# A change to a kernel

A Trainium2 kernel in raw Bass. Each change is traced through the code before it is run; then its result is given, and at the end why.

## The inputs

From the reference program:

~~~python
D_MODEL = 1024
BATCH = 1
SEQ = 256
DEPTH = 2
CHUNK = 64
Q_BLOCK = 128
NORM_EPS = 1e-6
NEG_INF = -1e30
N_EVEN = (DEPTH + 1) // 2
N_ODD = DEPTH // 2
RWKV_HEAD_DIM = 64
RWKV_WIDTH = D_MODEL // 2
RWKV_HEADS = RWKV_WIDTH // RWKV_HEAD_DIM
DECAY_LORA = 64
ICLR_LORA = 64
GATE_LORA = 160
RWKV_GN_EPS = 1e-5 * RWKV_HEAD_DIM
RWKV_SPLITS = (RWKV_WIDTH, 2 * RWKV_WIDTH, 3 * RWKV_WIDTH,
               3 * RWKV_WIDTH + DECAY_LORA, 3 * RWKV_WIDTH + DECAY_LORA + ICLR_LORA)
RWKV_COLS = 3 * RWKV_WIDTH + DECAY_LORA + ICLR_LORA + GATE_LORA
S5_WIDTH = D_MODEL - RWKV_WIDTH
S5_GROUP = 16
S5_GROUPS = S5_WIDTH // S5_GROUP
S5_STATE = 64
S5_DT_MIN = 1e-3
S5_DT_MAX = 1e-1
IN_COLS = RWKV_COLS + S5_WIDTH
MIX_WIDTH = RWKV_WIDTH + S5_WIDTH
DIFF_HEAD_DIM = 64
DIFF_V_DIM = 2 * DIFF_HEAD_DIM
DIFF_HEADS = D_MODEL // DIFF_V_DIM
DIFF_WIDTH = DIFF_HEADS * DIFF_V_DIM
MEM_LEN = 256
MEM_HEADS = 4
MEM_HEAD_DIM = D_MODEL // MEM_HEADS
D_FF = 2816
N_EXPERTS = 8
TOP_K = 2
def setup_inputs(seed=0):
    out = dict(first_inputs(seed))
    for name, value in second_inputs(seed + 1).items():
        if name != "x":
            out[name + "_2"] = value
    return out
def setup_inputs(seed=0):
    import zlib
    import numpy as np
    out = dict(_drawn_inputs(seed))
    spreads = {}
    factors = {'norm_xattn': 4.277,
     'norm_mem': 3.4,
     'xa_q_gain': 3.645,
     'xa_k_gain': 3.684,
     'rw_k_k': 7.463,
     's5_lam_re': 200.0,
     's5_b_glu': 2.719,
     'da_lam_q1': 25.817,
     'q_norm_2': 3.664,
     'conv_b_2': 5.832,
     'da_q_gain': 4.366,
     'da_k_gain': 4.727,
     'da_lam_k2': 4.632,
     'da_sub_gain': 4.121,
     'moe_b_router': 16.68}
    for name, (base, spread) in spreads.items():
        noise = np.random.default_rng([zlib.crc32(name.encode()), seed]).standard_normal(out[name].shape)
        drawn = base * np.exp(spread * noise) if base else spread * noise
        out[name] = jnp.asarray(drawn.astype(out[name].dtype))
    for name, factor in factors.items():
        out[name] = (out[name] * factor).astype(out[name].dtype)
    return out
~~~

## The kernel

This version passes the check below. Parts that the changes do not touch are left out, as marked.

~~~python
from contextlib import ExitStack
import numpy as np
import concourse.bass as bass
from concourse import mybir
F32 = mybir.dt.float32
F32R = mybir.dt.float32r
ALU = mybir.AluOpType
ACT = mybir.ActivationFunctionType
AX_X = mybir.AxisListType.X
P = 128
T = 256
TT = T // P
D = 1024
DT = D // P
EPS = 1e-6
# ... lines 16 to 30 left out
def const_arrays():
# ... lines 32 to 34 left out
    c["ident"] = np.eye(P, dtype=f)
# ... lines 36 to 43 left out
    c["upto"] = np.concatenate([(i[:, None] <= i[None, :]).astype(f), np.ones((P, P), f)], 1)
# ... lines 45 to 63 left out
    cos, sin = np.ones((96, T), f), np.zeros((96, T), f)
# ... lines 65 to 80 left out
        self.sem, self.base, self.total = sem, 0, 0
    def tick(self, n=1):
        self.total += n
        return n
    def at(self, n):
        return self.base + n
class Chunk:
    def __init__(self, slot, use, src, dst, pos):
        self.slot, self.use, self.src, self.dst, self.pos = slot, use, src, dst, pos
        self.release = None
def build(nc, ins, out, stop):
    with ExitStack() as ctx:
# ... lines 93 to 95 left out
        def sig(name):
            if name not in signals:
                signals[name] = Signal(ctx.enter_context(nc.semaphore(name)))
            return signals[name]
# ... lines 100 to 105 left out
        ident = sb("ident", P)
        ones = sb("ones", P)
# ... lines 108 to 111 left out
        misc = sb("misc", 16)
        both = ctx.enter_context(nc.psum_tensor("bank01", [P, 2, 512], F32))
        bank = [both[:, 0], both[:, 1]]
        next_two = ctx.enter_context(nc.psum_tensor("bank23", [P, 2, 512], F32))
        bank += [next_two[:, 0], next_two[:, 1]]
        bank += [ctx.enter_context(nc.psum_tensor(f"bank{i}", [P, 512], F32)) for i in range(4, 8)]
        EPS_COL, ZERO_COL, GN_COL, RS_COL, NLAM, ONE_COL, HALFPI = range(7)
        used = [0]
        def take(*shape):
            n = int(np.prod(shape))
            v = scratch[:, used[0]:used[0] + n]
            used[0] += n
            assert used[0] <= SCRATCH, used[0]
            names = " ".join(f"a{k}" for k in range(len(shape)))
            if len(shape) == 1:
                return v
            return v.rearrange(f"p ({names}) -> p {names}", **{f"a{k}": shape[k] for k in range(len(shape))})
# ... lines 129 to 141 left out
        block = ctx.enter_context(nc.Block())
# ... lines 143 to 147 left out
                def _(eng):
                    eng.drain().then_inc(fence.sem, 1)
                    eng.wait_ge(fence.sem, n)
# ... lines 151 to 179 left out
        def three(pe, dst, l, r, first, last_):
            pe.matmul(dst, l[0], r[0], start=first, stop=False, skip_group_check=True)
            pe.matmul(dst, l[0], r[1], start=False, stop=False, skip_group_check=True)
            return pe.matmul(dst, l[1], r[0], start=False, stop=last_, skip_group_check=True)
        def side_by_side(pe, b, l, x, k, first, last_):
            pe.matmul(b[:, :].rearrange("p (i t) -> p i t", i=2), l[0], x[:, 0:2, k], start=first, stop=False, skip_group_check=True)
            return pe.matmul(b[:, 0:T], l[1], x[:, 0, k], start=False, stop=last_, skip_group_check=True)
        def ordered(eng, s, ins_):
            ins_.then_inc(s.sem, s.tick())
            eng.wait_ge(s.sem, s.total)
        act_own, dve_own = sig("act_own"), sig("dve_own")
        def stay_on(pe, b, count):
            for _ in range(count):
                pe.matmul(bank[b][:, 0:P], ones[:], ones[:], start=True, stop=True)
        COLS = {}
        loads = []
        at = [0]
# ... lines 197 to 230 left out
        at[0] = 2 * P
# ... lines 232 to 303 left out
        x_hi, x_lo, x_squared, x_gathered = sig("x_hi"), sig("x_lo"), sig("x_squared"), sig("x_gathered")
# ... lines 305 to 313 left out
        def join_halves(dve, out, b):
            ordered(dve, dve_own, sum_of_halves(dve, out, b))
# ... lines 316 to 349 left out
        def gather_squares(count=DT):
            flow["x_hi"], flow["x_lo"], flow["gathered"] = x_hi.base, x_lo.base, x_gathered.base + count - 1
            @block.gpsimd
            def _(pool):
                for n in range(1, count):
                    pool.wait_ge(x_squared.sem, x_squared.at(n + 1))
                    if n > 1:
                        pool.wait_ge(x_gathered.sem, x_gathered.at(n - 1))
                    pool.tensor_tensor(x_sum, x_sum, x_sq[:, n % 2], ALU.add).then_inc(x_gathered.sem, x_gathered.tick())
# ... lines 359 to 361 left out
        def carry_square(act, n):
            if n >= 3:
                act.wait_ge(x_gathered.sem, x_gathered.at(n - 2))
# ... lines 365 to 371 left out
        def sum_x(pe, full=True, rows=False):
            pe.wait_ge(x_gathered.sem, flow["gathered"])
            if full:
                mm = pe.matmul(bank[7][:, 0:T], ones[:], x_sum, start=True, stop=True)
            for t in range(TT if rows else 0):
                mm = pe.matmul(bank[7][:, T + 2 * t:T + 2 * t + 2], x_sum[:, t * P:(t + 1) * P], ones[:, 0:2], start=True,
                               stop=True)
            mm.then_inc(x_summed.sem, x_summed.tick())
        def root_x(act, full=True, rows=False, load=False):
# ... lines 381 to 388 left out
            for log, src, _ in ends:
                i_ = act.activation(log, src, ACT.Ln, scale=1.0 / D, bias=misc[:, EPS_COL:EPS_COL + 1])
# ... lines 391 to 410 left out
            def _(pe):
                if begun:
                    banks = [begun[1]] + [next_bank(pe) for _ in range(3)]
                    weights.need(pe, c0 + 1)
                    out_share(pe, c0, 0, banks[0], (EARLY,), ready)
                    for n in (1, 3):
                        out_share(pe, c0, n, banks[n], range(EARLY + 1), ready)
                    for n in (0, 1, 3):
                        out_share(pe, c0, n, banks[n], range(EARLY + 1, DT - 1), ready)
                    for n, ks in ((0, (DT - 1,)), (1, (DT - 1,)), (2, range(DT)), (3, (DT - 1,))):
                        marks.append(out_share(pe, c0, n, banks[n], ks, ready))
                for n in range(len(marks), DT):
                    marks.append(tile3(pe, c0 + n // 2, n % 2 * P, o_parts, ready if n == 0 else None))
            @block.vector
            def _(dve):
                for n in range(DT):
                    dve.wait_ge(tiles_done.sem, marks[n])
                    dve.tensor_tensor(h[:, n], bank[(first + n) % 4][:, 0:T], h[:, n], ALU.add)\
                       .then_inc(evicted.sem, evicted.tick())
                    if n:
                        carry_lo(dve, n - 1, gain, plain)
                    if n % 2 == 0 and n:
                        weights.lower(dve, c0 + n // 2 - 1 + SPLITS)
                carry_lo(dve, DT - 1, gain, plain)
                weights.lower(dve, c0 + 3 + SPLITS)
            @block.scalar
            def _(act):
                for n in range(DT):
                    act.wait_ge(evicted.sem, first + n + 1)
                    carry_hi(act, n, gain, plain)
                    carry_square(act, n)
                    if n == 0 and early is not None:
                        early(act)
                    if n % 2:
                        weights.upper(act, c0 + n // 2 + SPLITS)
# ... lines 446 to 448 left out
            def _(dve):
                for b in range(4):
                    dve.wait_ge(tiles_done.sem, made[b])
                    dve.tensor_tensor(h[:, 2 * b:2 * b + 2], banks[b][:, :].rearrange("p (a b) -> p a b", a=2),
                                      h[:, 2 * b:2 * b + 2], ALU.add).then_inc(h_new.sem, h_new.tick())
                    if b < 3 and used_up[b] is not None:
                        weights.lower(dve, used_up[b])
                    for q in range(2):
                        carry_lo(dve, 2 * b + q, gain, False)
                weights.lower(dve, used_up[3])
            @block.scalar
            def _(act):
                for b in range(4):
                    if b < 3 and used_up[b] is not None:
                        weights.upper(act, used_up[b])
                    act.wait_ge(h_new.sem, h_new.at(b + 1))
                    for q in range(2):
                        carry_hi(act, 2 * b + q, gain, False)
                    for q in range(2):
                        carry_square(act, 2 * b + q)
                weights.upper(act, used_up[3])
            gather_squares()
        def tiles_of(chunks, widths=None):
            return [(c, a, min(P, c.dst.shape[2] - a)) for c in chunks for a in range(0, c.dst.shape[2], P)]
        EARLY = 5
        def attend(items, last, on=None, meanwhile=None, left=None):
            rebase()
            mark = used[0]
            C = len(items[0]["comps"])
            D_, S_ = (3, 4) if C == 1 else (2, 3)
# ... lines 479 to 484 stand in the diff
            o_squared, o_summed, o_rooted, o_normed = (sig(n) for n in ("squared", "summed", "rooted", "normed"))
            o_hi, o_lo = sig("parts_hi"), sig("parts_lo")
            N = len(items)
            tail = 0 if on is None else 6
            tiles_before = tile_no[0]
            def head(i, lag):
                hd, odd = divmod(i - lag, 2)
                return hd if on is not None and not odd and 0 <= hd < N // 2 else None
            def scores(i):
                return bank[i % S_][:, 0:C * T].rearrange("p (a b) -> p a b", a=C)
            @block.tensor
            def _(pe):
                for i in range(N + 3 + tail):
# ... lines 498 to 500 left out
                    if i < N:
                        nk = items[i]["nk"]
                        if "ready" in items[i]:
                            pe.wait_ge(*items[i]["ready"])
                        if i >= S_:
                            pe.wait_ge(soft_in.sem, soft_in.at(C * (i - S_ + 1)))
                        for c in range(C):
                            prods = items[i]["comps"][c][0]
                            for n, (l, r) in enumerate(prods):
                                mm = pe.matmul(scores(i)[:, c, 0:nk], l, r, start=n == 0, stop=n == len(prods) - 1)
                        mm.then_inc(scored.sem, scored.tick())
                    if 2 <= i < N + 2:
# ... lines 513 to 516 left out
                        for kt in range(items[j]["nk"] // P):
                            mm = pe.transpose(bank[4 + j % 2][:, kt * P:(kt + 1) * P],
                                              p[:, j % 4, 0, kt * P:(kt + 1) * P], ident[:])
                        mm.then_inc(turned.sem, turned.tick())
                    if 3 <= i < N + 3:
                        j = i - 3
                        kts = items[j]["nk"] // P
                        pe.wait_ge(moved.sem, moved.at(j + 1))
                        if on is None and j >= 2:
                            pe.wait_ge(stored.sem, stored.at(j - 1))
                        if on is not None and j >= 4 and j % 2 == 0:
                            pe.wait_ge(stored.sem, stored.at(j // 2 - 1))
                        base, rows, vals, _ = items[j]["out"]
                        b, at_ = (bank[6 + j % 2], 0) if on is None else (bank[6 + j // 2 % 2], j % 2 * P)
                        for m, val in enumerate(vals):
                            for kt in range(kts):
                                mm = pe.matmul(b[base:base + rows, at_ + m * P:at_ + (m + 1) * P], val(kt),
                                               pt[:, j % 3, kt], start=kt == 0, stop=kt == kts - 1)
                        mm.then_inc(mixed.sem, mixed.tick())
# ... lines 536 to 545 stand in the diff
                    if i < N:
                        nk = items[i]["nk"]
                        dve.wait_ge(scored.sem, scored.at(i + 1))
                        for c in range(C):
                            if i >= D_:
                                dve.wait_ge(raised.sem, raised.at(C * (i - D_) + c + 1))
                            dve.tensor_tensor_reduce(out=shifted[:, i % D_, c, 0:nk], in0=scores(i)[:, c, 0:nk],
                                                     in1=items[i]["comps"][c][1], scale=-items[i]["scale"],
                                                     scalar=3e38, op0=ALU.add, op1=ALU.min,
                                                     accum_out=small[:, i % 4, 4 * c:4 * c + 1])\
                               .then_inc(soft_in.sem, soft_in.tick())
                    if 1 <= i <= N:
                        j = i - 1
# ... lines 559 to 573 stand in the diff
                        weights.lower(dve, left)
                    if on is not None and 4 <= i < N + 4 and i % 2:
                        hd = (i - 4) // 2
                        dve.wait_ge(mixed.sem, mixed.at(2 * hd + 2))
                        dve.tensor_copy(on[:, hd % 4], bank[6 + hd % 2][:, 0:T]).then_inc(stored.sem, stored.tick())
                    if on is None and 4 <= i < N + 4:
                        j = i - 4
                        base, rows, vals, dst = items[j]["out"]
                        dve.wait_ge(mixed.sem, mixed.at(j + 1))
                        src = bank[6 + j % 2][base:base + rows, 0:len(vals) * P].rearrange("p (a b) -> p a b", b=P)
                        ordered(dve, dve_own, dve.tensor_copy(dst[0], src))
                        dve.tensor_tensor(dst[1], src, dst[0].bitcast(F32), ALU.subtract).then_inc(stored.sem, stored.tick())
                    hd = head(i, 8)
                    if hd is not None:
                        dve.wait_ge(o_rooted.sem, o_rooted.at(hd + 1))
                        dve.scalar_tensor_tensor(out=on[:, hd % 4], in0=on[:, hd % 4], scalar=misc[:, 8:9], in1=o_root,
                                                 op0=ALU.mult, op1=ALU.mult).then_inc(o_normed.sem, o_normed.tick())
                    hd = head(i, 9)
                    if hd is not None:
                        dve.wait_ge(o_hi.sem, o_hi.at(hd + 1))
                        dve.tensor_tensor(o_parts[:, 1, hd], on[:, hd % 4], o_parts[:, 0, hd].bitcast(F32), ALU.subtract)\
                           .then_inc(o_lo.sem, o_lo.tick())
                weights.lower(dve, last)
            @block.scalar
            def _(act):
                for i in range(N + 2 + tail):
                    if i < N:
                        nk = items[i]["nk"]
                        for c in range(C):
# ... lines 603 to 608 stand in the diff
                    if 2 <= i < N + 2:
                        j = i - 2
                        nk = items[j]["nk"]
                        act.wait_ge(turned.sem, turned.at(j + 1))
                        if j >= 3:
                            act.wait_ge(mixed.sem, mixed.at(j - 2))
                        act.activation(pt[:, j % 3, 0:nk // P],
                                       bank[4 + j % 2][:, 0:nk].rearrange("p (a b) -> p a b", b=P),
                                       ACT.Copy).then_inc(moved.sem, moved.tick())
                    hd = head(i, 6)
                    if hd is not None:
                        act.wait_ge(stored.sem, stored.at(hd + 1))
                        act.activation(o_sq[:, hd % 2], on[:, hd % 4], ACT.Square).then_inc(o_squared.sem, o_squared.tick())
                    hd = head(i, 8)
                    if hd is not None:
                        act.wait_ge(o_normed.sem, o_normed.at(hd + 1))
                        act.activation(o_parts[:, 0, hd], on[:, hd % 4], ACT.Copy).then_inc(o_hi.sem, o_hi.tick())
                    hd = head(i, 7)
# ... lines 627 to 633 stand in the diff
            return (stored.sem, stored.base) if on is None else (o_lo.sem, o_lo.base)
        def cross_attention(l, plan_, memory=None):
            rebase()
            release(2 * DT * T if memory else 0)
            q, no_bias = take(DT, T), take(T)
            if memory:
                k, v = memory
            else:
                k, v = take(DT, T), take(TT, D)
                xm = take_parts("memory_parts", 2, DT, T)
            if memory:
# ... lines 645 to 668 left out
            def _(pool):
                pool.memset(no_bias, 0.0).then_inc(cleared.sem, cleared.tick())
            @block.tensor
            def _(pe):
                def sums(g):
                    pe.wait_ge(squared.sem, squared.at(2 * g + 2))
                    for i in range(2):
                        mm = pe.matmul(bank[4 + g % 4][:, 0:T], ones[:], sq[:, (2 * g + i) % 8], start=i == 0, stop=i == 1)
# ... lines 677 to 703 left out
            def _(act):
                def roots(g):
# ... lines 706 to 710 left out
                    ordered(act, act_own, act.activation(log, bank[4 + g % 4][:, 0:T], ACT.Ln, scale=1.0 / 256,
                                                         bias=misc[:, EPS_COL:EPS_COL + 1]))
# ... lines 713 to 779 left out
            items = []
            for hd in range(4):
                for qt in range(TT):
                    qs = slice(qt * P, (qt + 1) * P)
                    items.append({
                        "nk": T, "scale": 256 ** -0.5, "ready": (normed.sem, normed.at(2 * (hd + (0 if memory else 4)) + 2)),
# ... lines 786 to 789 left out
            stored = attend(items, chunk_of(N - 1) + SPLITS, left=chunk_of(N - 3) + SPLITS if memory else None)
            release(0)
            return lambda k_: (stored[0], stored[1] + 2 * (k_ // 2) + 2)
        def up_and_down(xp, acts, c0, free, ready, after=None, wide=False, begin=None, emptied=None,
                        by_token=None, halves_from=None):
# ... lines 795 to 897 left out
        def swiglu(plan_, gain_next):
# ... lines 899 to 913 left out
            def _(act):
                act.wait_ge(sig("bias_boarded").sem, 16)
                act.dma_start(board_rows, board[None].to_broadcast([P, 6, 384]))\
# ... lines 917 to 932 left out
            def _(pool):
                for i in range(0, FT, 2):
                    for j in (i, i + 1):
                        pool.wait_ge(gated.sem, gated.at(j + 1))
                        if j >= 2:
                            pool.wait_ge(multiplied.sem, multiplied.at(j - 1))
                        pool.tensor_tensor(sgr[:, j % 2], sg[:, j % 2], x_root, ALU.mult)\
                            .then_inc(widened.sem, widened.tick())
                    for j in (i, i + 1):
                        rest_of_act(pool, j, prod, acts)
# ... lines 943 to 973 left out
            def _(act):
                act.dma_start(dst, ins[name]).then_inc(s_.sem, s_.tick(16))
        def diff_mixer(plan_):
            rebase()
            release(0)
            q, kz, v, bias = take(DT, T), take(DT, 2, T), take(TT, D), take(DT, T)
            distance, on, lam = take(T), take(4, T), take(8)
# ... lines 981 to 990 left out
            def _(pool):
                pool.memset(kz, 0.0).then_inc(cleared.sem, cleared.tick())
                pool.wait_ge(consts_in.sem, consts_in.at(16))
                for hd in range(DT):
                    pool.tensor_scalar(bias[:, hd], distance, -8.0 * 2.0 ** (-8.0 * (hd + 1) / DT), None, ALU.mult)\
                        .then_inc(cleared.sem, cleared.tick())
# ... lines 997 to 1001 left out
            def _(pe):
                marks.extend(together3(pe, [(chunk_of(n), n % 2 * P) for n in range(3)], x_parts, ready))
                for n in range(2, N):
# ... lines 1005 to 1014 left out
                    if n == LAM_AT:
                        pe.wait_ge(lam_ready.sem, lam_ready.at(2))
                        pe.matmul(bank[6][:, 0:2], ones[:], lam[:, 0:2], start=True, stop=True)\
# ... lines 1018 to 1028 left out
            def _(act):
                root_x(act, rows=True, load=True)
                for n in range(N):
# ... lines 1032 to 1043 left out
                    if u is not None:
# ... lines 1045 to 1047 left out
                        ordered(act, act_own, act.activation(log[:, u % 2], bank[4 + u % 2][:, :], ACT.Ln, scale=1.0 / 64,
                                                             bias=misc[:, EPS_COL:EPS_COL + 1]))
# ... lines 1050 to 1054 left out
            def _(dve):
# ... lines 1056 to 1058 left out
                dve.tensor_scalar(misc[:, 8:9], colv("da_sub_gain"), 1.0 - LAMBDA_INIT, None, ALU.mult)
# ... lines 1060 to 1076 left out
                for n in range(N):
# ... lines 1078 to 1091 left out
                    if n == LAM_AT + 4:
                        dve.wait_ge(lam_ready.sem, lam_ready.at(3))
                        ordered(dve, dve_own, dve.tensor_tensor(lam[:, 4:5], lam[:, 3:4], lam[:, 2:3], ALU.subtract))
                        dve.tensor_scalar(misc[:, NLAM:NLAM + 1], lam[:, 4:5], -LAMBDA_INIT, None, ALU.add)
# ... lines 1096 to 1100 left out
            items = []
            for hd in range(DT):
                for qt in range(TT):
                    qs, nk = slice(qt * P, (qt + 1) * P), (qt + 1) * P
                    items.append({
                        "nk": nk, "scale": 0.125, "ready": (normed.sem, normed.at(DT)),
                        "comps": [([(q[:, hd, qs], kz[:, hd, c, 0:nk])], bias[:, hd, T - nk:T]) for c in range(2)],
# ... lines 1108 to 1117 left out
            stored = attend(items, chunk_of(N - 1) + SPLITS, on, first_heads)
# ... lines 1119 to 1141 left out
            def _(act):
                for n in range(DT):
                    act.wait_ge(arrived.sem, n // 2 + 1)
                    carry_hi(act, n, gain, False)
                    carry_square(act, n)
                weights.upper(act, first_chunk + 2)
            @block.vector
            def _(dve):
                weights.lower(dve, first_chunk + 2)
# ... lines 1151 to 1180 left out
            def _(act):
                for b in range(3):
                    weights.upper(act, c0 + b + SPLITS)
            @block.vector
            def _(dve):
                for b in range(3):
                    weights.lower(dve, c0 + b + SPLITS)
# ... lines 1188 to 1206 left out
        def hybrid(l, plan_, wide):
# ... lines 1208 to 1234 left out
            def _(act):
                act.dma_start(row_f, ins["b_f_2"][l:l + 1].to_broadcast([P, 6])).then_inc(consts_in.sem, consts_in.tick(16))
# ... lines 1237 to 1255 left out
            last_of = {c: key for key, (c, _) in sorted(column.items(), key=lambda kv: place[kv[0]])}
            used_up = {("dec", 2) if key == ("fk", 2) else key: c for c, key in last_of.items()}
# ... lines 1258 to 1262 left out
            def _(pool):
                pool.wait_ge(evicted.sem, base + place["kr", 0] + 1)
                pool.memset(spread, 0.0).then_inc(cleared.sem, cleared.tick())
            @block.tensor
            def _(pe):
                def latent_sums(pe):
                    pe.wait_ge(squared.sem, squared.at(3))
                    for i in range(2):
                        pe.matmul(bank[6][:, 0:T], ones[:], sq[:, i], start=i == 0, stop=i == 1)
                    pe.matmul(bank[5][:, 0:T], ones[:], sq[:, 2], start=True, stop=True).then_inc(summed.sem, summed.tick())
# ... lines 1273 to 1332 left out
            def _(act):
                root_x(act, rows=True, load=l == 0)
                weights.upper(act, used_up["cq", 1] + SPLITS)
                for kind, n in order:
# ... lines 1337 to 1351 left out
                    if key == ("fv", 0):
                        act.wait_ge(summed.sem, summed.at(1))
                        for i, (b, div) in enumerate(((bank[6], 256), (bank[5], P))):
                            act.activation(log[:, i], b[:, 0:T], ACT.Ln, scale=1.0 / div, bias=misc[:, EPS_COL:EPS_COL + 1])\
# ... lines 1356 to 1359 left out
                    if key == ("fv", 1):
                        act.wait_ge(gate_ready.sem, gate_ready.at(1))
                        ordered(act, act_own, act.activation(lz, az, ACT.Exp, scale=-1.0))
                        act.activation(az, lz, ACT.Ln, bias=misc[:, ONE_COL:ONE_COL + 1])\
                           .then_inc(gate_ready.sem, gate_ready.tick())
            @block.vector
            def _(dve):
                dve.wait_ge(x_rooted.sem, x_rooted.at(1))
                for kind, n in order:
# ... lines 1369 to 1387 left out
                    elif kind == "fv" or kind == "av":
                        dst, r = fv if kind == "fv" else av, x_col[:, 2 * n:2 * n + 1]
                        if kind == "fv":
                            dve.scalar_tensor_tensor(out=z[:, n], in0=b[:, 384:390], scalar=r, in1=row_f, op0=ALU.mult,
                                                     op1=ALU.add).then_inc(dve_own.sem, dve_own.tick())
# ... lines 1393 to 1402 left out
                    elif kind == "sw":
                        w_ = 2 if n < 2 else 1
                        i_ = dve.tensor_tensor(rot[0:96, 2 * n:2 * n + w_], b[0:96, 0:w_ * T].rearrange("p (a b) -> p a b", a=w_),
                                               sin[0:96, None, :].to_broadcast([96, w_, T]), ALU.mult)
# ... lines 1407 to 1425 left out
                    if key == ("fv", 1):
                        dve.wait_ge(dve_own.sem, dve_own.total)
# ... lines 1428 to 1445 left out
                    if key == ("sw", 2):
                        dve.tensor_copy(mk[64:96], mq[64:96, 4:5].to_broadcast([32, 4, T])).then_inc(normed.sem, normed.tick())
                dve.wait_ge(sig("bias_boarded").sem, 64)
            bias = memn[:, 0:6]
            pairs = []
            for m in range(DT):
                for qt in range(TT):
                    qs, nk = slice(qt * P, (qt + 1) * P), (qt + 1) * P
# ... lines 1454 to 1467 left out
        def attend_rows(pairs, last, o_rows, ready, begin):
# ... lines 1469 to 1471 left out
            scored, soft_in, raised = sig("scored"), sig("soft_in"), sig("raised")
# ... lines 1473 to 1477 left out
            def scores(n, q):
                nk = (pairs[n][1] + 1) * P
# ... lines 1480 to 1493 left out
            def _(pe):
                pe.wait_ge(*ready)
                for n in range(N + 7):
# ... lines 1497 to 1507 left out
                    if 2 <= n < N + 2:
                        j = n - 2
                        kts = pairs[j][1] + 1
                        pe.wait_ge(raised.sem, raised.at(2 * j + 2))
# ... lines 1512 to 1544 left out
            def _(dve):
                for n in range(N + 7):
# ... lines 1547 to 1549 left out
                    if 0 <= j < N:
                        dve.wait_ge(mixed.sem, mixed.at(j + 1))
                        dve.reciprocal(inverse[:, j % 2], weighed(j)[:, :, 64]).then_inc(inverted.sem, inverted.tick())
                    if n < N:
                        dve.wait_ge(scored.sem, scored.at(n + 1))
                        if n >= 2:
                            dve.wait_ge(raised.sem, raised.at(2 * n - 2))
                        for q, (_, scale, bias, _) in enumerate(pairs[n][2]):
                            nk = (pairs[n][1] + 1) * P
# ... lines 1559 to 1561 left out
                    if 0 <= j < N:
                        m, qt, _ = pairs[j]
# ... lines 1564 to 1571 left out
            def _(act):
                for n in range(N + 7):
# ... lines 1574 to 1577 left out
                    if 2 <= n < N + 2:
                        j = n - 2
                        nk = 2 * (pairs[j][1] + 1) * P
# ... lines 1581 to 1585 left out
                    if n < N:
                        nk = (pairs[n][1] + 1) * P
                        for q in range(2):
# ... lines 1589 to 1591 left out
                            act.activation(p[:, n % 3, q, 0:nk], shifted[:, n % 2, q, 0:nk], ACT.Exp, bias=least[:, n % 4, q:q + 1],
                                           scale=-1.0).then_inc(raised.sem, raised.tick())
# ... lines 1594 to 1596 left out
        def conv_ffn(l, plan_, gain, x_first):
# ... lines 1598 to 1637 left out
            def _(act):
                root_x(act)
                weights.upper(act, c0 + SPLITS + 2)
                for n in range(NT + 2):
                    i = 2 * (n // 4) + n % 2
                    if n < NT:
# ... lines 1644 to 1650 left out
                        act.activation(u[:, n % 4], bank[bank_of(n)][:, 0:T], ACT.Identity, scale=taps(f"w{l}2", n),
                                       bias=taps(f"b{l}", n)).then_inc(based.sem, based.tick())
# ... lines 1653 to 1724 left out
            def _(pool):
                for i in range(FT):
                    rest_of_act(pool, i, prod, acts)
# ... lines 1728 to 1730 left out
        def turn_and_carry(made, y, post, gain, left, parts=x_parts):
# ... lines 1732 to 1745 left out
            def _(act):
                for t in range(TT):
# ... lines 1748 to 1754 left out
                    ordered(act, act_own, act.activation(log[:, t:t + 1], sums[:, 2 * t + 1:2 * t + 2], ACT.Ln,
                                                         bias=eps[:, t:t + 1]))
# ... lines 1757 to 1768 left out
            def _(pool):
                for t in range(TT):
                    pool.wait_ge(squared.sem, squared.at(2 * t + 1))
                    pool.tensor_scalar(eps[:, t:t + 1], sums[:, 2 * t:2 * t + 1], EPS, None, ALU.add)\
                        .then_inc(based.sem, based.tick())
# ... lines 1774 to 1792 left out
            def _(dve):
                for n, c in ((0, slice(0, 512)), (1, slice(0, 512)), (2, slice(0, 256)), (2, slice(256, 512))):
                    dve.wait_ge(rooted.sem, rooted.at(n // 2 + 1))
                    to, src, r = scale_rows_on(n)
                    dve.tensor_scalar(to[:, c], src[:, c], r, None, ALU.mult).then_inc(scaled.sem, scaled.tick())
                for n in range(DT + 1):
                    if n < DT:
                        dve.wait_ge(rows_turned.sem, rows_turned.at(n + 1 if n < 2 else 2 + n // 2))
                        dve.scalar_tensor_tensor(out=h[:, n], in0=turned_to(n), scalar=post(n), in1=h[:, n], op0=ALU.mult,
                                                 op1=ALU.add).then_inc(added.sem, added.tick())
                    if n:
                        carry_lo(dve, n - 1, gain, False, parts)
                for c in left:
                    weights.lower(dve, c)
            gather_squares()
        def finish_rows(made, y):
# ... lines 1809 to 1819 left out
            def _(act):
                for t in range(TT):
                    for half in range(2):
                        n = 2 * t + half
                        act.wait_ge(tiles_done.sem, made[n])
                        if t:
                            act.wait_ge(squared.sem, squared.at(half + 1))
                        act.activation(wasted[:, half], bank[4 + n][:, :], ACT.Square, scale=1.0 / 32,
                                       accum_out=sums[:, n:n + 1]).then_inc(squared.sem, squared.tick())
                    act.wait_ge(squared.sem, squared.at(2 * t + 2))
                    act.wait_ge(based.sem, based.at(t + 1))
                    ordered(act, act_own, act.activation(log[:, t:t + 1], sums[:, 2 * t + 1:2 * t + 2], ACT.Ln,
                                                         bias=eps[:, t:t + 1]))
                    act.activation(root[:, t:t + 1], log[:, t:t + 1], ACT.Exp, scale=-0.5)\
                       .then_inc(rooted.sem, rooted.tick())
            @block.gpsimd
            def _(pool):
                for t in range(TT):
                    pool.wait_ge(squared.sem, squared.at(2 * t + 1))
                    pool.tensor_scalar(eps[:, t:t + 1], sums[:, 2 * t:2 * t + 1], EPS, None, ALU.add)\
                        .then_inc(based.sem, based.tick())
# ... lines 1841 to 1863 left out
            def _(act):
                store(act, 2)
                act.wait_ge(stored.sem, stored.at(64))
# ... lines 1867 to 1909 left out
        def front(y, k0, v0, mixed):
# ... lines 1911 to 1979 left out
            def _(pool):
                pool.memset(tables, 0.0).then_inc(cleared.sem, cleared.tick())
                pool.memset(ones[:], 1.0).then_inc(cleared.sem, cleared.tick())
                for c_, v_ in ((EPS_COL, EPS), (ZERO_COL, 0.0), (GN_COL, 1e-5 * 64), (RS_COL, 9 * LN2), (ONE_COL, 1.0)):
                    pool.memset(misc[:, c_:c_ + 1], v_).then_inc(cleared.sem, cleared.tick())
            @block.sync
            def _(sp):
                sp.wait_ge(cleared.sem, cleared.at(1))
                for piece in first:
                    vector_load(sp, piece, vectors_in)
                    vectors_in.tick(16)
            @block.vector
            def _(dve):
                for b in range(4):
                    dve.wait_ge(turned.sem, turned.at(b + 1))
                    dve.tensor_copy(h[:, 2 * b:2 * b + 2], bank[4 + b][:, :].rearrange("p (a b) -> p a b", a=2))\
                       .then_inc(dve_own.sem, dve_own.tick())
                    copied.append(dve_own.total)
                dve.wait_ge(turned.sem, turned.at(5))
                dve.tensor_copy(col[:, 0:P], bank[2][:, 0:P]).then_inc(dve_own.sem, dve_own.tick())
                for n in range(DT):
                    dve.wait_ge(turned.sem, turned.at(n + 6))
                    dve.tensor_copy(memn[:, n], bank[(0, 1, 3)[n % 3]][:, 0:T]).then_inc(dve_own.sem, dve_own.tick())
                    copied.append(dve_own.total)
                dve.wait_ge(dve_own.sem, dve_own.total)
            @block.scalar
            def _(act):
                act.dma_start(mrow, ins["mem"][0].rearrange("(t p) d -> p t d", p=P)).then_inc(memory_in.sem, memory_in.tick(16))
                act.dma_start(ident[:], ins["c_ident"]).then_inc(consts_in.sem, consts_in.tick(16))
# ... lines 2009 to 2020 left out
                ordered(act, act_own, act.activation(stat[:, 2:4], stat[:, 0:2], ACT.Ln, scale=1.0 / D,
                                                     bias=misc[:, EPS_COL:EPS_COL + 1]))
# ... lines 2023 to 2029 left out
                def square(t):
                    act.wait_ge(dve_own.sem, copied[t // 2])
# ... lines 2032 to 2034 left out
                for t in range(DT):
                    act.wait_ge(dve_own.sem, copied[4 + t])
# ... lines 2037 to 2041 left out
            def _(pe):
# ... lines 2043 to 2051 left out
                pe.transpose(bank[2][:, 0:P], tables[:, 0], ident[:]).then_inc(turned.sem, turned.tick())
                pe.wait_ge(moved.sem, moved.at(2))
                for n in range(DT):
                    if n >= 3:
                        pe.wait_ge(dve_own.sem, copied[4 + n - 3])
# ... lines 2057 to 2185 left out
            def _(pool):
                pool.memset(wide, 0.0).then_inc(zeroed.sem, zeroed.tick())
                pool.memset(ct[:, 0:2], 0.0).then_inc(zeroed.sem, zeroed.tick())
                for t in range(DT):
                    pool.wait_ge(k_rooted.sem, k_rooted.at(t // 4 + 1))
                    pool.tensor_tensor(k0[:, t], k0[:, t], krs[:, t // 2], ALU.mult).then_inc(k_normed.sem, k_normed.tick())
            @block.scalar
            def _(act):
# ... lines 2194 to 2209 left out
                def k_roots(n):
                    act.wait_ge(k_summed.sem, k_summed.at(2 * n + 2))
                    for q in range(2):
                        ordered(act, act_own, act.activation(kln[:, q], bank[2 * n][:, q * T:(q + 1) * T], ACT.Ln, scale=1.0 / 256,
                                                             bias=misc[:, EPS_COL:EPS_COL + 1]))
# ... lines 2215 to 2276 left out
            def _(dve):
                def o(i_):
                    ordered(dve, dve_own, i_)
                def table_rows(m, g0, g1, a_, b_):
                    gs = slice(g0, g1)
                    cm, sm = (v_[:, gs, m - 1:m].to_broadcast([P, g1 - g0, m]) for v_ in (cosw, sinw))
# ... lines 2283 to 2356 left out
                for p in range(S // 2):
# ... lines 2358 to 2363 left out
                    dve.tensor_tensor(pa, src, cc, ALU.mult).then_inc(dve_own.sem, dve_own.tick())
# ... lines 2365 to 2368 left out
                    dve.tensor_tensor(pa[:, :, 0], pa[:, :, 0], pb[:, :, 1], ALU.add).then_inc(dve_own.sem, dve_own.tick())
                    o(dve.tensor_tensor(pa[:, :, 1], pa[:, :, 1], pb[:, :, 0], ALU.subtract))
                    for part in range(2):
                        for x in range(2):
                            j = 2 * p + x
                            dve.tensor_tensor_scan(pa[:, x, part], mag[:, j:j + 1].to_broadcast([P, T]), pa[:, x, part], 0.0,
                                                   ALU.mult, ALU.add).then_inc(dve_own.sem, dve_own.tick())
                    dve.wait_ge(dve_own.sem, dve_own.total)
                    if p >= 3:
                        dve.wait_ge(used_state.sem, used_state.at((p - 3) // 2 + 1))
                    dve.tensor_tensor(pairs[p][0], pa, cc, ALU.mult).then_inc(dve_own.sem, dve_own.tick())
# ... lines 2380 to 2389 left out
        def rwkv(y, v0, mixed, late, plan_):
# ... lines 2391 to 2408 left out
            def _(pool):
                pool.memset(resets, 1.0).then_inc(reset_in.sem, reset_in.tick())
                pool.wait_ge(reset_in.sem, reset_in.at(1))
                pool.memset(resets.rearrange("p j (c t) -> p j c t", c=CH)[:, :, :, 0:1], 0.0)\
                    .then_inc(reset_in.sem, reset_in.tick())
            squashed, raised, taken = sig("lora_squashed"), sig("lora_product"), sig("lora_taken")
# ... lines 2415 to 2425 left out
            def _(pe):
# ... lines 2427 to 2432 left out
                def raise_(part):
                    for j in range(4):
# ... lines 2435 to 2442 left out
                        mm.then_inc(raised.sem, raised.tick())
# ... lines 2444 to 2490 left out
            def _(act):
                act.activation(lo[0:64, 0], lo[0:64, 0], ACT.Tanh).then_inc(squashed.sem, squashed.tick())
                for n in range(8):
                    part, j = divmod(n, 4)
                    act.wait_ge(raised.sem, raised.at(n + 1))
                    act.activation((ld, a)[part][:, j], bank[raise_bank(n)][:, 0:T], ACT.Sigmoid,
                                   bias=colv(("rw_w0", "rw_a0")[part], 1, j)).then_inc(taken.sem, taken.tick())
# ... lines 2498 to 2524 left out
                for j in range(4):
                    act.wait_ge(raised.sem, raised.at(9 + j))
# ... lines 2527 to 2531 left out
                for n in range(4):
                    act.wait_ge(glu_made.sem, glu_made.at(n // 2 * 2 + 2))
                    act.activation(sg[:, n], bank[4 + n // 2][:, n % 2 * T:(n % 2 + 1) * T], ACT.Sigmoid,
                                   bias=colv("s5_b_glu", 1, n)).then_inc(gated.sem, gated.tick())
            @block.vector
            def _(dve):
# ... lines 2538 to 2570 left out
                dve.wait_ge(raised.sem, raised.at(12))
# ... lines 2572 to 2634 left out
            def _(pe):
# ... lines 2636 to 2710 left out
                for hd in range(H):
                    pe.matmul(drive(hd), br[:, H + hd, 0], vt[:, 1, hd * 64:hd * 64 + 64], start=hd < 2, stop=False,
                              skip_group_check=True)
# ... lines 2714 to 2730 left out
                for hd in range(H):
                    j, s, rows = hd // 2, slice(hd * 64, hd * 64 + 64), rows_of_head(hd)
                    pe.matmul(bank[2][rows, j * 64:j * 64 + 64], kct[:, s], vt[:, 0, s], start=j == 0, stop=False,
                              skip_group_check=True)
                pe.wait_ge(u_ready.sem, u_ready.at(1))
                for hd in range(H):
                    j, s, rows = hd // 2, slice(hd * 64, hd * 64 + 64), rows_of_head(hd)
                    mm = pe.matmul(bank[2][rows, j * 64:j * 64 + 64], bct[:, s], wu[:, 0, 1, s], start=False, stop=j == 3,
                                   skip_group_check=True)
                mm.then_inc(s_made.sem, s_made.tick())
                def values_out(cc):
                    for hd in range(H):
                        j, s, rows = hd // 2, slice(hd * 64, hd * 64 + 64), rows_of_head(hd)
                        pe.matmul(bank[cc][rows, j * P:(j + 1) * P], vt[:, cc, s], br[:, cc * H + hd, 1], start=j == 0, stop=False,
                                  skip_group_check=True)
# ... lines 2746 to 2783 left out
                for hd in range(H):
                    j, rows = hd // 2, rows_of_head(hd)
                    pe.matmul(bank[1][rows, j * P:(j + 1) * P], state[rows, j], kr[rows, j, 1, 1], start=False, stop=False,
                              skip_group_check=True)
# ... lines 2788 to 2812 left out
            def _(dve):
# ... lines 2814 to 2846 left out
                for n in range(LV * NG + 1):
# ... lines 2848 to 2867 left out
                    if n % 4 == 2 and n < 16:
# ... lines 2869 to 2871 left out
                        dve.tensor_scalar(g[:, n // 4], g[:, n // 4], colv("rw_ln_w", 1, n // 4), None, ALU.mult)\
                           .then_inc(dve_own.sem, dve_own.tick())
# ... lines 2874 to 2888 left out
                dve.tensor_tensor(state, bank[2][:, 0:T].rearrange("p (j s) -> p j s", j=4),
                                  carried[:, :, None].to_broadcast([P, 4, 64]), ALU.mult).then_inc(s_ready.sem, s_ready.tick())
                dve.wait_ge(dve_own.sem, dve_own.total)
                dve.wait_ge(rooted.sem, rooted.at(1))
                normed(0, 0, 4).then_inc(dve_own.sem, dve_own.tick())
# ... lines 2894 to 2903 left out
            def _(act):
# ... lines 2905 to 2908 left out
                def roots(cc):
                    ts = slice(cc * P, (cc + 1) * P)
                    act.wait_ge(summed.sem, summed.at(cc + 1))
                    ordered(act, act_own, act.activation(rstd[:, :, ts], four(bank[2 + cc][:, :]), ACT.Ln, scale=1.0 / 64,
                                                         bias=misc[:, GN_COL:GN_COL + 1]))
# ... lines 2914 to 2976 left out
        def moe(c0, o_ready, gain, gain_next):
# ... lines 2978 to 3006 left out
            def _(pool):
                pool.wait_ge(evicted.sem, tile_no[0] + 1)
                pool.memset(wr, 0.0).then_inc(cleared.sem, cleared.tick())
# ... lines 3010 to 3022 left out
            def _(pe):
# ... lines 3024 to 3038 left out
                pe.wait_ge(x_gathered.sem, flow["gathered"])
# ... lines 3040 to 3062 left out
            def _(act):
                for n in range(4):
                    if n == 2:
                        root_x(act, full=False, rows=True)
                    half, t = divmod(n, 2)
                    act.wait_ge(turned.sem, turned.at(n + 1))
                    act.activation(xt_parts[0][:, t, half * 512:(half + 1) * 512], bank[(free + n) % 4][:, :], ACT.Copy)\
                       .then_inc(copied.sem, copied.tick())
                act.wait_ge(chosen.sem, chosen.at(2))
                act.activation(top[:, 3], top[:, 2], ACT.Exp).then_inc(chosen.sem, chosen.tick())
# ... lines 3073 to 3387 left out
            def leave(pe, e):
                for half in range(2):
                    wait(pe, y_out, e, half + 1)
                    pe.matmul(bank[4 + half][:, :], minus[:], ye_parts[:, 0, half * 512:(half + 1) * 512], start=False,
                              stop=True, skip_group_check=True).then_inc(y_left.sem, 1)
# ... lines 3393 to 3608 left out
            def _(act):
                act.wait_ge(turned.sem, turned.at(4))
                for m in range(2):
                    upper(act, 0, m, 0)
                tokens_in(act, 0, range(4), FIRST_HI)
                act.wait_ge(crowd_known.sem, crowd_known.at(1))
                many = crowded(act)
                with act.If(many == 0):
                    act_fast(act)
                with act.Else():
                    shares_in(act, 0, 9, FIRST_HI[0])
                    with act.Fori(0, E) as e:
                        expert_copies(act, e)
                    for n in range(2):
                        upper_ahead(act, ahead + n)
# ... lines 3624 to 3682 left out
        def _(sp):
            last = [(None, None)] * RING
            for c in plan:
                if callable(c):
                    c(sp, last)
                    continue
                if last[c.slot][0] is not None:
                    sp.wait_ge(*last[c.slot])
                sp.dma_start(c.dst, c.src).then_inc(landed[c.slot].sem, 16)
                last[c.slot] = c.release
            stores(sp)
# ... lines 3694 to 3715 left out
~~~

## The check

Each version is built for the chip and then run in the instruction-level simulator with its race detector on. The run must end, and the outputs must be finite and agree with the reference within bounds. A version can fail by a data race, a semaphore race, a deadlock, NaN or inf, wrong values, a read of memory that it has not written, or a refusal by the build. The simulator fills memory that was never written with NaN and refuses most reads of bytes that still belong to an earlier tile.

## Change 1, to the kernel above

~~~diff
--- before.py
+++ after.py
@@ -479,6 +479,7 @@
             shifted, p, pt = take(D_, C, T), take(4, C, T), take(3, 2, P)
             small = take(4, 8)
             if on is not None:
+                floors, floor_in = take(len(items)), sig("x_gathered")
                 o_sq, o_log, o_root = x_sq, x_log, x_root
             scored, soft_in, raised, weighed = sig("scored"), sig("soft_in"), sig("raised"), sig("weighed")
             turned, moved, mixed, stored = sig("turned"), sig("moved"), sig("mixed"), sig("out_copied")
@@ -536,10 +537,23 @@
                     hd = head(i, 7)
                     if hd is not None:
                         pe.wait_ge(o_squared.sem, o_squared.at(hd + 1))
-                        pe.matmul(bank[3][:, 0:T], ones[:], o_sq[:, hd % 2], start=True, stop=True)\
+                        pe.wait_ge(floor_in.sem, floor_in.at(2 * hd + 2))
+                        for qt in range(TT):
+                            pe.matmul(bank[3][:, qt * P:(qt + 1) * P],
+                                      floors[:, 2 * hd + qt:2 * hd + qt + 1].to_broadcast([P, P]), ident[:],
+                                      start=qt == 0, stop=False, skip_group_check=True)
+                        pe.matmul(bank[3][:, 0:T], ones[:], o_sq[:, hd % 2], start=False, stop=True, skip_group_check=True)\
                           .then_inc(o_summed.sem, o_summed.tick())
                         if hd >= N // 2 - 2:
                             meanwhile(pe, (o_lo.sem, o_lo.base), range(EARLY - 1) if hd < N // 2 - 1 else (EARLY - 1,))
+            if on is not None:
+                @block.gpsimd
+                def _(pool):
+                    for j in range(N):
+                        pool.wait_ge(raised.sem, raised.at(C * j + 1))
+                        total = small[:, j % 4, 2:3]
+                        pool.tensor_scalar(floors[:, j:j + 1], total, total, P * EPS, ALU.mult, ALU.mult)\
+                            .then_inc(floor_in.sem, floor_in.tick())
             @block.vector
             def _(dve):
                 for i in range(N + 4 + tail):
@@ -559,15 +573,15 @@
                         nk = items[j]["nk"]
                         sm = small[:, j % 4]
                         dve.wait_ge(raised.sem, raised.at(C * (j + 1)))
-                        by_comp = sm[:, 0:4 * C].rearrange("p (c k) -> p c k", c=C)
-                        ordered(dve, dve_own, dve.reciprocal(by_comp[:, :, 3], by_comp[:, :, 2]))
                         if C == 2:
-                            ordered(dve, dve_own, dve.tensor_scalar(p[:, j % 4, 1, 0:nk], p[:, j % 4, 1, 0:nk], sm[:, 7:8],
-                                                                    misc[:, NLAM:NLAM + 1], ALU.mult, ALU.mult))
-                            dve.scalar_tensor_tensor(out=p[:, j % 4, 0, 0:nk], in0=p[:, j % 4, 0, 0:nk],
-                                                     scalar=sm[:, 3:4], in1=p[:, j % 4, 1, 0:nk], op0=ALU.mult,
+                            ordered(dve, dve_own, dve.reciprocal(sm[:, 7:8], sm[:, 6:7]))
+                            ordered(dve, dve_own, dve.tensor_scalar(sm[:, 3:4], sm[:, 2:3], misc[:, NLAM:NLAM + 1], sm[:, 7:8],
+                                                                    ALU.mult, ALU.mult))
+                            dve.scalar_tensor_tensor(out=p[:, j % 4, 0, 0:nk], in0=p[:, j % 4, 1, 0:nk],
+                                                     scalar=sm[:, 3:4], in1=p[:, j % 4, 0, 0:nk], op0=ALU.mult,
                                                      op1=ALU.add).then_inc(weighed.sem, weighed.tick())
                         else:
+                            ordered(dve, dve_own, dve.reciprocal(sm[:, 3:4], sm[:, 2:3]))
                             dve.tensor_scalar(p[:, j % 4, 0, 0:nk], p[:, j % 4, 0, 0:nk], sm[:, 3:4], None, ALU.mult)\
                                .then_inc(weighed.sem, weighed.tick())
                     if i == 2 and left is not None:
@@ -603,6 +617,8 @@
                             act.wait_ge(soft_in.sem, soft_in.at(C * i + c + 1))
                             if i >= 4:
                                 act.wait_ge(turned.sem, turned.at(i - 3))
+                                if on is not None and c == 0:
+                                    act.wait_ge(floor_in.sem, floor_in.at(i - 3))
                             sm = small[:, i % 4, 4 * c:4 * c + 4]
                             act.activation(p[:, i % 4, c, 0:nk], shifted[:, i % D_, c, 0:nk], ACT.Exp, bias=sm[:, 0:1],
                                            scale=-1.0, accum_out=sm[:, 2:3]).then_inc(raised.sem, raised.tick())
@@ -627,7 +643,7 @@
                     if hd is not None:
                         act.wait_ge(o_summed.sem, o_summed.at(hd + 1))
                         ordered(act, act_own, act.activation(o_log, bank[3][:, 0:T], ACT.Ln, scale=1.0 / P,
-                                                             bias=misc[:, EPS_COL:EPS_COL + 1]))
+                                                             bias=misc[:, ZERO_COL:ZERO_COL + 1]))
                         act.activation(o_root, o_log, ACT.Exp, scale=-0.5).then_inc(o_rooted.sem, o_rooted.tick())
                 weights.upper(act, last)
             release(mark)
~~~

### Trace

**1. The hunks.**
- Hunk 1: `floors = take(len(items))`, 16 fp32 columns at the end of the attend scratch. `floor_in` is the existing signal `x_gathered`.
- Hunk 2: PE waits on `floor_in`, then two `floors` x `ident` matmuls go into `bank[3]` columns 0:128 and 128:256, and the `ones` x `o_sq` matmul becomes `start=False`. A gpsimd block writes `floors` from `small[:, j % 4, 2:3]`.
- Hunk 3: DVE no longer normalises both components. It forms `sm[3] = sm[2] * NLAM / sm[6]`, then p0 + sm[3] * p1. C == 1 keeps one reciprocal.
- Hunk 4: ScalarE waits `floor_in.at(i - 3)` before component 0.
- Hunk 5: the Ln bias changes from `EPS_COL` to `ZERO_COL`.

**2. Algebra.** Before: w = p0/s0 + NLAM·p1/s1. After: w' = p0 + (s0·NLAM/s1)·p1 = s0·w. The head output is s0·o for each query. The old root was (mean o² + EPS)^-½. The new sum is P·EPS·s0² + Σ(s0·o)², which Ln scales by 1/P to s0²(mean o² + EPS). The root carries 1/s0 and `on * o_root` cancels it. The new `scalar_tensor_tensor` has in0 = p1, scalar `sm[:, 3:4]`, in1 = p0, as required. Since exp is taken relative to the row's extreme, s0 lies in about [1, 256], so neither its square nor the Ln leaves range.

**3. Is the floor on the right axis?** `on` is [value dim, query], so the floor must vary along columns. The stationary operand is `floors[k, j]` repeated over m and the moving operand is `ident[k, n]`. The output [m, n] = Σk floors[k]·ident[k, n] = floors[n]. Column n is query n of tile qt, and item 2·hd + qt is that tile because items run head first, then qt. It matches.

**4. Bits of bank 3.** With C == 2, `S_` is 3, so scores use banks 0 to 2. For qt = 0, `start=True` clears the bits of the whole 2 KiB bank, writes columns 0:128 and sets their bits. For qt = 1, `start=False` meets clear bits at 128:256 and overwrites. The `ones` matmul then finds bits set on 0:256 and adds. The Trainium skill's PSUM page gives this behaviour: `first_mm` clears the bank, and an unflagged write overwrites where the bit is clear. No other matmul stands between the three, so the group is sound on the next head too, whatever bits remained.

**5. Can PE overwrite bank 3 while ScalarE reads it?** For head hd + 1, PE first waits `o_squared.at(hd + 2)`. ScalarE issues that square at i = 2hd + 8. Its Ln of head hd ran at i = 2hd + 7 under `ordered(act, act_own, ...)`, which waits for completion. Both new matmuls stand after the `o_squared` wait, and the increment remains on the last of the three. That line closes it.

**6. Pool block.** j = 0 waits `raised.at(1)`, component 0 of item 0, whose activation carries `accum_out=sm[:, 2:3]` and the increment. j = 1 waits 3, and j = 15 waits 31 of 32. The source is SBUF, the output is SBUF, the scalar is a [P, 1] fp32 pointer and the other an immediate; nothing touches PSUM. DVE writes columns 0, 3, 4 and 7 of `small`, never 2, so only ScalarE's next write of column 2 conflicts.

**7. Reuse of `small` column 2.** ScalarE at i = 4 writes slot 0 after `floor_in.at(1)`, which is pool item 0. At i = 9, slot 1, it waits 6, which covers j = 5. At i = 15 it waits 12, which covers j = 11. Component 1 writes column 6, which pool does not read, so guarding only c == 0 suffices. DVE's reads of columns 2 and 6 precede `weighed`, hence the transposes and `turned.at(i - 3)`.

**8. p1.** DVE now reads p1 instead of rewriting it. ScalarE overwrites p[i % 4, 1] only after `turned.at(i - 3)`, behind `weighed` of item i - 4. The wait `raised.at(C * (j + 1))` before the first reciprocal covers both components. The reciprocal to `sm[7]`, the product to `sm[3]` and its use are separated by two `ordered` waits. `misc` NLAM is read by the same engine as before, at the same stage.

**9. Does PE or ScalarE wait for ever?** PE at i = 2hd + 7 waits `floor_in.at(2hd + 2)`: head 0 needs 2, head 7 needs 16, and pool gives 16. Pool depends only on ScalarE exponentials of earlier items. ScalarE at i needs pool item i - 4, whose `raised` came four trips before. No cycle forms.

**10. Sharing `x_gathered`.** Only gpsimd increments it, in queue order, in both uses. `flow["gathered"]` is an absolute value already passed in `diff_mixer`, whose `sum_x` feeds the roots and q, so attend's increments follow that wait. `attend` calls `rebase()` before its ticks, so `floor_in.at(1)` is not met by old counts. Afterwards, `gather_squares` records `x_gathered.base + count - 1` and `carry_square` waits `x_gathered.at(n - 2)`. Were base left at attend's start, 16 extra counts would satisfy those early and allow a race on `x_sq`. Whether the output projection rebases first lies in the omitted lines 391 to 410. The printed interfaces hand over absolute values (`stored.base`, `o_lo.base`, `first + n + 1`), which keep meaning across a rebase at that point. The printed lines show no stale base, though they do not exclude one.

**11. `floors` bytes.** It is taken after `small`, so no existing slice moves, and growth is 64 bytes per partition. Pool's first write follows an exponential, behind scores and `normed.at(DT)`, so earlier projection work on q and k is done. Each column is written once and never reused inside attend. PE's last read is behind `o_summed` of head 7, then root, `o_normed`, `o_hi` and `o_lo`. The bodies of `take`'s limit and `release` are left out.

**12. Operands and cross attention.** `floors` and `ident` are both fp32 SBUF, the pair of kinds already used in `pe.transpose(..., p, ident)`. A step-0 column pattern is an ordinary access pattern for a read; the Trainium skill does not say it is refused. `ZERO_COL` is memset to 0.0. With `on is None`, no pool block and no floor wait exist, and the reciprocal of `sm[2]` into `sm[3]` is what the old code did for C = 1.

**13. Weighing.** No printed line leads to a failure. The riskiest new access is ScalarE's rewrite of `small` column 2 against pool's read, closed by `act.wait_ge(floor_in.sem, floor_in.at(i - 3))`. The residual risk is the base of the shared `x_gathered` after attend, which would appear as a data race; the broadcast stationary operand comes second. The forecast is that the version passes.

Verdict before the run: it passes the check (chance of passing: 77 in 100).

### Result

The version passed the check. It also gave the right result on a Trainium2 chip.

## Why change 1 passed

A near version failed with a data race:

~~~text
PsumBankConflict: PSUM bank conflict (core 0): Activation READ(bank23) and the earlier PE WRITE(bank23) both use PSUM bank 3, partitions 0-31, and nothing orders them: the earlier instruction is PE instruction #3666 and engine Activation is only synchronized with PE instructions through #3662.
Prior Instruction I-6887 :  PE Matmult out=[dt.float32@bank23_set+640:[[1024, 128], [1, 128]]] in=[dt.float32@ident_set:[[128, 128], [1, 128]], dt.float32@scratch_set+21101:[[33600, 128], [0, 128]]] start_tensor_calc=False stop_tensor_calc=False tile_size=(128, 128) tile_position=(0, 0) 
[cut]
~~~

From that version to this one:

~~~diff
--- before.py
+++ after.py
@@ -537,4 +537,5 @@
                     hd = head(i, 7)
                     if hd is not None:
+                        pe.wait_ge(o_squared.sem, o_squared.at(hd + 1))
                         pe.wait_ge(floor_in.sem, floor_in.at(2 * hd + 2))
                         for qt in range(TT):
@@ -542,5 +543,4 @@
                                       floors[:, 2 * hd + qt:2 * hd + qt + 1].to_broadcast([P, P]), ident[:],
                                       start=qt == 0, stop=False, skip_group_check=True)
-                        pe.wait_ge(o_squared.sem, o_squared.at(hd + 1))
                         pe.matmul(bank[3][:, 0:T], ones[:], o_sq[:, hd % 2], start=False, stop=True, skip_group_check=True)\
                           .then_inc(o_summed.sem, o_summed.tick())
~~~

The place most easily broken is `bank[3]`. ScalarE's Ln of one head reads it while PE may begin the next head's three matmuls.

In this version all three stand after `pe.wait_ge(o_squared.sem, o_squared.at(hd + 1))`. For head hd + 1 that wait needs the Square of ScalarE trip 2hd + 8. ScalarE reaches it only after the Ln of trip 2hd + 7, whose `ordered(act, act_own, ...)` waits for completion.

The near version put the two floor matmuls before this wait, behind `floor_in` alone. For head hd + 1 that count needs only item 2hd + 3, long before the Ln. Up to trip 18 the printed `moved` wait still orders the bank. PE trips 19 and 21 (heads 6 and 7) have none, so the race likely lies there.

The message fits: `bank23_set+640` is bank 3, column 128, the qt = 1 floor matmul with its [0, 128] operand. The reader is Activation, likely the previous head's Ln. The rule, from the message and the PSUM page, is that two engines on one bank and quadrant need an order. In the kernel before the change, the single `ones` matmul stood behind the same wait.

The trace in hindsight. The forecast was right. Step 5 decided it: it placed both floor matmuls after the `o_squared` wait and the Ln before the Square. The near version lacked the first of these.

Step 11 is false in part: "The bodies of `take`'s limit and `release` are left out". The body of `take` is printed with `assert used[0] <= SCRATCH`; only the value of `SCRATCH` and the code of `release` are missing.

The recounts hold: waits 1, 6 and 12 in step 7, 31 of 32 in step 6, 16 in step 9, 64 bytes in step 11.

Step 10 rested on left-out lines (`rebase`, the output projection). The pass settles that doubt for the simulator, and the build's acceptance settles step 12's broadcast operand.

To carry over. When matmuls are added in front of an existing one in the same PSUM bank, check that the wait ordering the bank's previous reader stands before the first new write. Run the tail trips too, where waits of the main loop no longer execute.
